# A change to a kernel

A Trainium2 kernel in raw Bass. Each change is traced through the code before it is run; then its result is given, and at the end why.

## The inputs

From the reference program:

~~~python
D_MODEL = 2048
BATCH = 1
SEQ = 256
DEPTH = 1
CHUNK = 64
N_META = 16
ATT_HEADS = 16
ATT_HEAD_DIM = 128
ATT_WIDTH = ATT_HEADS * ATT_HEAD_DIM
CONV_WIDTH = D_MODEL
CONV_GROUPS = 16
CONV_K = 3
Q_BLOCK = 128
EPS = 1e-6
_IN_SIZES = (ATT_WIDTH, ATT_WIDTH, ATT_WIDTH, ATT_HEADS, ATT_WIDTH,
             CONV_WIDTH, CONV_WIDTH, CONV_WIDTH, CONV_WIDTH, D_MODEL, D_MODEL)
N_IN = 4 * ATT_WIDTH + ATT_HEADS + 4 * CONV_WIDTH + 2 * D_MODEL
kernel_name = "fox_shortconv_gated_hybrid_block"
_drawn_inputs = setup_inputs
def setup_inputs(seed: int = 0) -> dict:
    key = jax.random.key(seed)
    ks = jax.random.split(key, 11)
    f32 = jnp.float32
    x = jax.random.normal(ks[0], (BATCH, SEQ, D_MODEL), f32)
    meta_tokens = jax.random.normal(ks[1], (N_META, D_MODEL), f32)
    norm_gain = 1.0 + 0.01 * jax.random.normal(ks[2], (DEPTH, D_MODEL), f32)
    w_in = jax.random.normal(ks[3], (DEPTH, D_MODEL, N_IN), f32) * D_MODEL ** -0.5
    b_f = (jnp.linspace(1.0, 6.0, ATT_HEADS, dtype=f32)[None, :]
           + 0.1 * jax.random.normal(ks[4], (DEPTH, ATT_HEADS), f32))
    conv_w = jax.random.normal(ks[5], (DEPTH, CONV_K, CONV_WIDTH), f32) * CONV_K ** -0.5
    w_att_o = jax.random.normal(ks[6], (DEPTH, ATT_WIDTH, D_MODEL), f32) * ATT_WIDTH ** -0.5
    w_conv_o = jax.random.normal(ks[7], (DEPTH, CONV_WIDTH, D_MODEL), f32) * CONV_WIDTH ** -0.5
    w_out = jax.random.normal(ks[8], (DEPTH, D_MODEL, D_MODEL), f32) * D_MODEL ** -0.5
    final_gain = 1.0 + 0.01 * jax.random.normal(ks[9], (D_MODEL,), f32)
    return {"x": x, "meta_tokens": meta_tokens, "norm_gain": norm_gain, "w_in": w_in,
            "b_f": b_f, "conv_w": conv_w, "w_att_o": w_att_o, "w_conv_o": w_conv_o,
            "w_out": w_out, "final_gain": final_gain}
def setup_inputs(seed=0):
    import zlib
    import numpy as np
    out = dict(_drawn_inputs(seed))
    spreads = {}
    factors = {}
    for name, (base, spread) in spreads.items():
        noise = np.random.default_rng([zlib.crc32(name.encode()), seed]).standard_normal(out[name].shape)
        drawn = base * np.exp(spread * noise) if base else spread * noise
        out[name] = __import__('jax').numpy.asarray(drawn.astype(out[name].dtype))
    for name, factor in factors.items():
        out[name] = (out[name] * factor).astype(out[name].dtype)
    return out
~~~

## The kernel

This version passes the check below. Parts that the changes do not touch are left out, as marked.

~~~python
from contextlib import ExitStack
import concourse.bass as bass
from concourse import mybir
F32 = mybir.dt.float32
F32R = mybir.dt.float32r
ALU = mybir.AluOpType
ACT = mybir.ActivationFunctionType
AX = mybir.AxisListType
P = 128
D = 2048
SEQ = 256
META = 16
# ... lines 13 to 19 left out
KT = D // P
PAIRS = KT // 2
# ... lines 22 to 27 left out
UNIT = 1024
RAW, RING, LEAD = 4, 8, 5
UK = 4
PER = KT // UK
N_CONV, N_F, N_ATT, N_OUT = 4 * PER, 2, 3 * PER, 2 * KT
CONV_UNITS = N_CONV * PAIRS
GROUPS, GROUP_COLS = 6, 1024
GROUP_UNITS = (CONV_UNITS - N_CONV) // GROUPS
STEPS = KT // 2
A_AFTER = (0, 1, 2, 3, 4, 5, 6, 7)
B_AFTER = (9, 10, 11, 12, 13, 14, 15, 16)
STEP_AFTER = A_AFTER + B_AFTER
GROUP_SLOTS = GROUP_UNITS + 2 * len(STEP_AFTER)
CONV_RING, QUADS = 5, 3
HOSTED = GROUPS * 2 * len(STEP_AFTER)
F_K, F_LO = 8, 2 * HEADS
# ... lines 44 to 63 stand in the diff
    found = []
    for first, stop in ((0, 8), (8, 12), (12, 16)):
        found += [(k, c) for c in range(2) for k in range(first, stop)]
# ... lines 67 to 73 stand in the diff
U_WC = U_F + N_F
U_ATT = U_WC + N_BRANCH
U_WA = U_ATT + N_ATT * PAIRS
# ... lines 77 to 82 stand in the diff
NAT = KT // NAT_K
K0 = META + P
# ... lines 85 to 87 left out
HI, LO = 0, 1
# ... lines 89 to 92 left out
FREE_A = {"conv": 1, "wc": 1 + 2 * PAIRS, "att": 1 + 2 * PAIRS + NB // 2,
# ... lines 94 to 103 left out
S1, S2, S3, S4 = range(4)
# ... lines 105 to 115 left out
def hi_slot(c):
    return (c - U_WIDE) % CONV_RING if c < U_WIDE else (c - U_WIDE + CONV_RING) % RING
def lo_slot(c):
    return (hi_slot(c) + 3) % RING
def slot_reused(c):
    return RING + c - (CONV_RING if c < U_WIDE else RING) + 1
# ... lines 122 to 131 left out
def sums_after(n):
# ... lines 133 to 135 left out
    found = []
    for step, after in enumerate(STEP_AFTER):
        before = STEP_AFTER[step - 1] if step > 0 else -3
# ... lines 139 to 145 left out
def sums_made(g, step, part):
    per = STEPS + 3 * STEPS
    return g * per + (step + 1 if step < STEPS else STEPS + 3 * (step - STEPS) + part + 1)
def hybrid_block(nc, x, meta_tokens, norm_gain, w_in, b_f, conv_w, w_att_o, w_conv_o, w_out,
                 final_gain, neg_c_dram, out):
    at, end = {}, {}
# ... lines 152 to 154 left out
        at[name] = base
# ... lines 156 to 165 left out
    def place(reg, name, shape, dtype=F32):
        t = nc.alloc_sbuf_tensor_at(name, shape, dtype, offset=at[reg])
        size = 4
        for s in shape[1:]:
            size *= s
        at[reg] += (size + 31) // 32 * 32
        assert at[reg] <= end[reg], name
        return t
# ... lines 174 to 182 left out
    merged = nc.alloc_sbuf_tensor_at("merged", [P, 2, HALF], F32, offset=merged_at)
# ... lines 184 to 197 left out
    w_raw = place("raw", "w_raw", [P, RAW, UNIT])
    spare_at = at["hi"] + CONV_RING * UNIT * 4
# ... lines 200 to 207 stand in the diff
    x_nat = place("o", "x_nat", [P, 2, D])
    meta_nat = place("o", "meta_nat", [META, D])
    square = place("m", "square", [P, 2, D])
    meta_t = place("m", "meta_t", [P, KT, META])
    p_at = at["p"]
# ... lines 213 to 227 left out
    conv.append(u_sb)
    conv_gated = conv[1]
    stage = [place("p", f"stage{n}", [P, HALF]) for n in range(3)]
    p5 = place("p", "p5", [P, HALF])
    sum_t1 = nc.alloc_sbuf_tensor_at("sum_t1", [P, 2, STEPS, P], F32, offset=o_at + KT * SEQ * 2)
# ... lines 233 to 239 stand in the diff
    f_l = place("m", "f_l", [HEADS, TOK])
    f_mn = place("m", "f_mn", [HEADS, TOK])
# ... lines 242 to 245 left out
    at["m"] = m_at
# ... lines 247 to 262 left out
    at["m"] = m_at
    m_hi = place("m", "m_hi", [P, KT, SEQ], F32R)
    gate_nat = nc.alloc_sbuf_tensor_at("gate_nat", [P, 2, HALF], F32,
# ... lines 266 to 272 stand in the diff
    x_res = place("h", "x_res", [P, 2, D])
    gain_b = place("h", "gain_b", [P, D])
    x_hi = place("h", "x_hi", [P, HALF], F32R)
    x_lo = place("h", "x_lo", [P, HALF], F32R)
# ... lines 277 to 281 left out
    with ExitStack() as ctx:
        ps = ctx.enter_context(nc.psum_tensor("ps", [P, 8, 512], F32))
        sem = lambda name: ctx.enter_context(nc.semaphore(name))
        x_landed = [[sem(f"x_landed{t}{c}") for c in range(2)] for t in range(2)]
        meta_landed = sem("meta_landed")
        warm = sem("warm")
# ... lines 288 to 293 stand in the diff
        w_first = sem("w_first")
        free = {A: sem("free_a"), B: sem("free_b"), C: sem("free_c"), E: sem("free_e")}
# ... lines 296 to 322 left out
        t_landed, t_stored = ([sem(f"{name}{n}") for n in range(2)] for name in ("t_landed", "t_stored"))
        t_summed = sem("t_summed")
        os_made, os_rounded, os_split = sem("os_made"), sem("os_rounded"), sem("os_split")
        os_stored, os_landed = sem("os_stored"), sem("os_landed")
        p_kept, c11_summed, u_kept, right_made = sem("p_kept"), sem("c11_summed"), sem("u_kept"), sem("right_made")
        kq_rounded, v_rounded, p_rounded = sem("kq_rounded"), sem("v_rounded"), sem("p_rounded")
        s_done, exp_done, v_turned, p_turned, pv_done = (
            sem("s_done"), sem("exp_done"), sem("v_turned"), sem("p_turned"), sem("pv_done"))
# ... lines 331 to 338 left out
            sem("y_added"), sem("y_ss"), sem("y_gained"), sem("y_var"), sem("y_rstd"))
        y_scaled = [sem("y_scaled_left"), sem("y_scaled_right")]
# ... lines 341 to 352 stand in the diff
        Y_PIECES = [(0, slice(0, UNIT)), (0, slice(UNIT, D)),
                    (1, slice(0, UNIT)), (1, slice(UNIT, UNIT + HALF)), (1, slice(UNIT + HALF, D))]
# ... lines 355 to 359 left out
        def y_bank(cols, t):
            return OUT_BANK[cols.start // UNIT] + 2 * t + cols.start % UNIT // HALF
# ... lines 362 to 365 left out
        def nat_unit(first, nb, j):
# ... lines 367 to 372 stand in the diff
            return (g * len(STEP_AFTER) + step) % QUADS
        def quad_fill(g, step):
            return ((g * len(STEP_AFTER) + step) // QUADS + 1) * 32
        def group_out(g, part):
            t, half = part // 2, part % 2
            col = g % 2 * GROUP_COLS + half * HALF
            return gates[g // 2, t * P:(t + 1) * P, col:col + HALF]
# ... lines 380 to 389 left out
        def f_weights(c):
            return w_hi[:, hi_slot(c), :].rearrange("p (k n) -> p k n", k=F_K)
# ... lines 392 to 405 stand in the diff
                sp.dma_start(t_quads[:, i % 2, :, :, :], w_att_k[:, 2 * i:2 * i + 2, UNIT:D].rearrange(
                    "p k (n c) -> p k n c", n=2)).then_inc(t_landed[i % 2], 16)
            def store_t(i):
                sp.wait_ge(t_summed, T_SUMS * (i + 1))
# ... lines 410 to 424 stand in the diff
                kind, first, *rest = WA_ORDER[n]
                if kind == "n":
                    j = rest[0]
                    load(None, 0, U_WA + n, w_att_k[:, j * NAT_K:(j + 1) * NAT_K, first * HALF:(first + 1) * HALF],
                         k=NAT_K)
                elif kind == "a":
# ... lines 431 to 433 left out
                else:
                    for made in (first,) if kind == "b" else (2 * first, 2 * first + 1):
                        sp.wait_ge(t_stored[made % 2], (made // 2 + 1) * 16)
                    if kind == "b":
                        load(None, 0, U_WA + n, t_dram[first, :, T4:T3 + 1, :], k=2)
                    else:
                        part = T1 if kind == "t1" else T2
# ... lines 441 to 447 left out
            def load_conv(n):
                if n >= RAW:
                    sp.wait_ge(w_split, RAW + conv_slot(n - RAW) + 1)
# ... lines 451 to 453 left out
                sp.dma_start(w_raw[:, n % RAW, :].rearrange("p (k n) -> p k n", k=UK),
                             w_in_k[:, rows, col:col + 2 * P]).then_inc(w_landed[n % RAW], 16)
            def load_quad(g, step):
                s = g * len(STEP_AFTER) + step
                if s >= QUADS:
                    before = divmod(s - QUADS, len(STEP_AFTER))
                    sp.wait_ge(w_split, RAW + step_slot(*before) + 2)
                q, k = quad(g, step), 2 * (step % STEPS)
                col = (COL_MC, COL_MA, COL_Z)[g // 2] + g % 2 * GROUP_COLS
                sp.dma_start(quads[:, q, 0, :], w_in_k[:, k, col:col + GROUP_COLS]).then_inc(quad_landed[q], 16)
# ... lines 464 to 468 left out
            for t in range(2):
                for c in range(2):
                    cols = slice(c * D // 2, (c + 1) * D // 2)
                    sp.dma_start(x_nat[:, t, cols], x[t * P:(t + 1) * P, cols]).then_inc(x_landed[t][c], 16)
            sp.dma_start(bf[:], b_f.rearrange("a h -> h a")).then_inc(bf_landed, 16)
# ... lines 474 to 491 left out
            sp.wait_ge(w_used, RING + U_OUT)
            sp.dma_start(x_res[:], x.rearrange("(t p) d -> p t d", p=P)).then_inc(x_res_landed, 16)
            sp.dma_start(gain_b[:], final_gain.partition_broadcast(P)).then_inc(gain_landed, 16)
            for t in range(2):
                for n in range(2):
                    for side in (1, 0)[:2 - max(n, t)]:
                        cols = slice(side * UNIT + n * HALF, side * UNIT + (n + 1) * HALF)
                        sp.wait_ge(y_scaled[side], 2 * t + n + 1)
                        sp.dma_start(out[t * P:(t + 1) * P, cols], y[:, t, cols]).then_inc(stored, 16)
            sp.wait_ge(stored, 7 * 16)
        @block.gpsimd
        def _(pool):
# ... lines 504 to 508 left out
            nc.gpsimd.affine_select(out=ident[:], in_=ident[:], pattern=[[-1, P]], compare_op=ALU.is_equal,
                                    fill=0.0, base=0, channel_multiplier=1).then_inc(consts, 1)
# ... lines 511 to 525 left out
            with pool.Fori(0, PAIRS) as i:
                pool.wait_ge(bias_landed, i * 16 + 16)
                pool.wait_ge(free[C], i * 3 + FREE_C["att"])
                for b in range(2):
# ... lines 530 to 539 stand in the diff
                                        ALU.pow).then_inc(y_rstd, 1)
# ... lines 541 to 553 stand in the diff
            act.dma_start(chan_rows[TAPS * KT:(TAPS + 1) * KT, :], norm_gain.rearrange("a (k p) -> (a k) p", p=P)
                          ).then_inc(rows_landed, 16)
# ... lines 556 to 569 left out
            nc.scalar.copy(h[:, HI, :, 0:META], meta_t[:]).then_inc(meta_rounded, 1)
# ... lines 571 to 590 left out
            def round_conv(n):
                c = conv_slot(n)
                act.wait_ge(w_landed[n % RAW], n // RAW * 16 + 16)
                act.wait_ge(w_used, slot_reused(c))
                nc.scalar.copy(w_hi[:, hi_slot(c), :], w_raw[:, n % RAW, :]).then_inc(w_rounded, 1)
            def round_step(g, step):
                c, q = step_slot(g, step), quad(g, step)
                if step < STEPS:
                    act.wait_ge(quad_landed[q], quad_fill(g, step))
                    act.wait_ge(w_used, slot_reused(c))
                    nc.scalar.copy(w_hi[:, hi_slot(c), :].rearrange("p (b n) -> p b n", b=2), quads[:, q, :, 0:HALF]
                                   ).then_inc(w_rounded, 1)
                    act.wait_ge(t_made, sums_made(g, step, 0))
                    act.wait_ge(w_used, slot_reused(c + 1))
                    nc.scalar.copy(w_hi[:, hi_slot(c + 1), 0:HALF], quads[:, q, 0, HALF:]).then_inc(w_rounded, 1)
                else:
                    act.wait_ge(t_made, sums_made(g, step, 1))
                    act.wait_ge(w_used, slot_reused(c))
# ... lines 609 to 690 left out
            act.wait_ge(w_used, RING + U_F + N_F)
            nc.scalar.copy(f_low[:], ps[F_LO:F_LO + HEADS, C, 0:TOK]).then_inc(f_act, 1)
# ... lines 693 to 698 left out
            def load_gate(which, nb, dst):
                act.dma_start(dst, gates[which].rearrange("(t p) n -> p t n", p=P)[:, :, nat_cols(nb)]
                              ).then_inc(gate_landed, 16)
            def make_gate(which, nb, dst):
                act.wait_ge(gate_landed, (which * NB + nb + 1) * 16)
                nc.scalar.activation(dst, dst, ACT.Sigmoid).then_inc(gate_made, 1)
            for nb in range(NB):
                for j in range(1, NAT + 1):
                    round_unit(None, 0, nat_unit(U_WC, nb, j) + LEAD)
                    if j == 1:
                        if nb > 0:
                            act.wait_ge(free[nat_bank(nb - 1)], FREE_A["wc"] + (nb - 1) // 2 + 1)
                        else:
                            for part in range(4):
                                act.wait_ge(gate_stored[part], 2 * 16)
# ... lines 714 to 717 left out
            for part in range(4):
                act.wait_ge(gate_stored[part], GROUPS * 16)
            def finish_pair(i, j):
# ... lines 721 to 737 left out
                    act.wait_ge(z_turned, i + 1)
                    nc.scalar.activation(gate[:], z_turned_ps(), ACT.Tanh, scale=0.5).then_inc(z_tanh, 1)
# ... lines 740 to 751 stand in the diff
                        act.wait_ge(bias_made, i + 1)
                        act.dma_start(neg_cb[:], neg_c_dram[i * 2:i * 2 + 2, :].partition_broadcast(P)
# ... lines 754 to 756 left out
                    if j == PER:
                        act.wait_ge(w_used, RING + U_ATT + i * N_ATT + j)
                        bank = att_bank(i, K_OF)
                        nc.scalar.copy(k_hi[:], ps[:, bank:bank + 2, 0:TOK]).then_inc(kq_rounded, 1)
                    if j == 2 * PER:
                        act.wait_ge(free[att_bank(i, Q_OF)], att_free(i, Q_OF) + 1)
                        nc.scalar.copy(q_hi[:], joined[:]).then_inc(kq_rounded, 1)
# ... lines 764 to 771 left out
                    if j == 3 * PER:
                        act.wait_ge(w_used, RING + U_ATT + i * N_ATT + j)
                        bank = att_bank(i, V_OF)
                        nc.scalar.copy(v_t[:], ps[:, bank:bank + 2, 0:2 * P])
                        nc.scalar.copy(v_tail_t[:], ps[:, bank:bank + 2, META:TOK].rearrange(
                            "p b (t n) -> p b t n", n=P)[:, :, :, P - META:P]).then_inc(free[bank], 1)
                    if i > 0 or j > 1:
                        round_unit(None, 0, U_ATT + i * N_ATT + j + LEAD_5)
            def round_m(nb):
                act.wait_ge(m_turned, nb + 1)
# ... lines 782 to 802 stand in the diff
                    nc.scalar.copy(left_c[:, 1, :], ps[:, P1_BANK, :]).then_inc(u_kept, 1)
                for nb, place in enumerate(M_ROUND):
                    if n == place:
# ... lines 806 to 811 stand in the diff
            nc.scalar.copy(x_hi[:], x_res[:, fold_t, fold_cols]).then_inc(x_rounded, 1)
            for n, (t, cols) in enumerate(Y_PIECES):
# ... lines 814 to 830 left out
        def _(dve):
            def split_unit(i, per, c):
                dve.wait_ge(w_rounded, count(i, per, c + 1))
                if i is None and U_F <= c < U_F + N_F:
                    nc.vector.tensor_tensor(f_weights(c)[:, :, F_LO:F_LO + HEADS], f_raw(c)[:, :, 0:HEADS],
# ... lines 836 to 842 stand in the diff
                                        AX.X, ALU.add).then_inc(free[bank], 1)
            dve.sem_inc(w_split, RAW)
            dve.sem_inc(w_used, RING)
            dve.wait_ge(meta_landed, 16)
            nc.vector.tensor_tensor_reduce(out=square_meta[:], in0=meta_nat[:], in1=meta_nat[:], scale=1.0,
                                           scalar=0.0, op0=ALU.mult, op1=ALU.add,
# ... lines 849 to 853 left out
            def mean_square(t):
                dve.wait_ge(ss_act, 2 * t + 2)
                dve.wait_ge(ss_dve, t + 2)
                nc.vector.scalar_tensor_tensor(out=var[:, t:t + 1], in0=sumsq[:, t, 1:2], scalar=1.0 / D,
                                               in1=sums[:, t:t + 1], op0=ALU.mult, op1=ALU.add).then_inc(var_done, 1)
# ... lines 859 to 862 left out
            def meta_gains():
                dve.wait_ge(chan_done, 1)
                dve.wait_ge(meta_rstd_turned, 1)
                nc.vector.tensor_tensor(meta_gain[:],
                                        ps[:, META_BANK + 1, P:P + META].unsqueeze(1).to_broadcast([P, KT, META]),
                                        chan[:, TAPS, :].unsqueeze(2).to_broadcast([P, KT, META]),
                                        ALU.mult).then_inc(meta_gained, 1)
            def scale_meta():
# ... lines 871 to 873 left out
                nc.vector.tensor_tensor(halves(meta_t[:]),
                                        ps[:, META_BANK:META_BANK + 2, 0:P].rearrange("p n (k m) -> p n k m", m=META),
                                        halves(meta_gain[:]), ALU.mult).then_inc(meta_scaled, 1)
            def split_meta():
                dve.wait_ge(meta_rounded, 1)
                nc.vector.tensor_tensor(h[:, LO, :, 0:META], meta_t[:], h[:, HI, :, 0:META].bitcast(F32),
                                        ALU.subtract).then_inc(meta_split, 1)
# ... lines 881 to 892 left out
            def split_first(c, j, parts):
                dve.wait_ge(w_rounded, c + 1)
# ... lines 895 to 933 left out
            def add_weights(g, step, part):
                q = quad(g, step)
                b11, b12, b21, b22 = (quads[:, q, k, n * HALF:(n + 1) * HALF] for k in range(2) for n in range(2))
# ... lines 937 to 975 left out
            a11, a12 = sum_t0[:, 0, :, :], sum_t0[:, 1, :, :]
            a21, a22 = sum_t1[:, 0, :, :], sum_t1[:, 1, :, :]
# ... lines 978 to 1093 left out
            nc.vector.tensor_tensor(f_nlog[:], f_l[:], f_mn[:], ALU.subtract).then_inc(f_dve, 1)
            dve.wait_ge(f_dve, 3)
            nc.vector.tensor_tensor_scan(out=neg_c[:], data0=f_one[:], data1=f_nlog[:], initial=0.0,
                                         op0=ALU.mult, op1=ALU.add).then_inc(f_dve, 1)
            for part in range(4):
                dve.wait_ge(gate_stored[part], GROUPS * 16)
            for nb in range(NB):
# ... lines 1101 to 1103 left out
                dve.wait_ge(w_used, RING + nat_unit(U_WC, nb + 1, 0))
# ... lines 1105 to 1107 left out
            def finish_pair(i, j):
# ... lines 1109 to 1124 left out
                if j == 5:
                    dve.wait_ge(z_tanh, i + 1)
                    nc.vector.scalar_tensor_tensor(out=gate[:], in0=gate[:], scalar=1.0, in1=z_turned_ps(),
                                                   op0=ALU.add, op1=ALU.mult).then_inc(free[C], 1)
                    dve.wait_ge(pv_done, i + 1)
# ... lines 1130 to 1132 left out
                    nc.vector.scalar_tensor_tensor(out=prod2[:], in0=joined[:], scalar=0.5, in1=gate[:],
                                                   op0=ALU.mult, op1=ALU.mult).then_inc(att_step, 1)
                if j == 6:
                    dve.wait_ge(o_rounded, PAIRS + i + 1)
                    nc.vector.tensor_tensor(o[:, LO, i * 2:i * 2 + 2, :], prod2[:],
                                            o[:, HI, i * 2:i * 2 + 2, :].bitcast(F32), ALU.subtract
# ... lines 1139 to 1157 stand in the diff
                if n == 0:
                    dve.wait_ge(t_landed[i % 2], (i // 2 + 1) * 16)
                    nc.vector.tensor_tensor(t(T3), b12, b22, ALU.add).then_inc(t_summed, 1)
# ... lines 1161 to 1168 left out
            for i in range(PAIRS):
                steps = i * ATT_STEPS
                for j in range(1, N_ATT + 1):
                    if i > 0:
                        finish_pair(i - 1, j)
# ... lines 1174 to 1180 stand in the diff
                        bank = att_bank(i, K_OF)
                        dve.wait_ge(kq_rounded, 2 * i + 1)
                        nc.vector.tensor_tensor(k_lo[:], ps[:, bank:bank + 2, 0:TOK], k_hi[:].bitcast(F32),
                                                ALU.subtract).then_inc(free[bank], 1)
                    if j == 2 * PER:
                        bank = att_bank(i, Q_OF)
                        dve.wait_ge(w_used, RING + U_ATT + i * N_ATT + j)
# ... lines 1188 to 1192 left out
                    if j == 10:
# ... lines 1194 to 1203 left out
                        nc.vector.tensor_scalar(nmax[:], smax[:], -1.0, None, ALU.mult).then_inc(att_step, 1)
# ... lines 1205 to 1222 left out
            def split_m(nb):
                dve.wait_ge(m_rounded, nb + 1)
                nc.vector.tensor_tensor(m_lo[:, m_tiles(nb), :], turned_m(nb), m_hi[:, m_tiles(nb), :].bitcast(F32),
                                        ALU.subtract).then_inc(m_split, 1)
# ... lines 1227 to 1229 left out
            def merge_whole(nb):
                bank = nat_bank(nb)
                dve.wait_ge(w_used, RING + U_WA + (LEFT_END, RIGHT_END)[nb] + 1)
                dve.wait_ge(gate_made, NB + nb + 1)
                if nb > 0:
# ... lines 1235 to 1241 stand in the diff
            def combine():
                dve.wait_ge(u_kept, 1)
                dve.wait_ge(p_kept, 2)
                u, v, c12, c22 = left_c[:, 1, :], left_c[:, 1, :], right_c[:, 0, :], right_c[:, 1, :]
# ... lines 1246 to 1250 left out
            def merge_products(nb):
                dve.wait_ge(gate_made, NB + nb + 1)
                dve.wait_ge(m_turned, nb)
# ... lines 1254 to 1264 stand in the diff
            def split_m(nb):
                dve.wait_ge(m_rounded, nb + 1)
# ... lines 1267 to 1274 stand in the diff
                                            ).then_inc(c11_summed, 1)
                if n == N_WA:
                    combine()
                for nb, place in enumerate(GATED):
# ... lines 1279 to 1324 left out
        def _(pe):
            def project(i, per, c, bank, src, part, kt0, blocks=2, k_in=UK,
                        before=None, after=None, pieces=None):
                if not pieces:
                    pe.wait_ge(w_split, count(i, per, RAW + c + 1))
# ... lines 1330 to 1391 left out
            ALL, REAL, CONV = slice(0, TOK), slice(META, TOK), slice(META - TAPS + 1, TOK)
# ... lines 1393 to 1418 left out
            def conv_unit(n):
# ... lines 1420 to 1423 left out
                part = CONV if j < 2 * PER else REAL
# ... lines 1425 to 1430 left out
            def strassen_step(g, step):
                c, s = step_slot(g, step), step % STEPS
                first, last_one = s == 0, s == STEPS - 1
                left, right = slice(0, HALF), slice(HALF, UNIT)
                one = lambda cols: (w_hi[:, hi_slot(c), cols], w_lo[:, lo_slot(c), cols])
                two = lambda cols: (w_hi[:, hi_slot(c + 1), cols], w_lo[:, lo_slot(c + 1), cols])
# ... lines 1437 to 1477 left out
            for j in range(PER):
                def before(k):
# ... lines 1480 to 1484 left out
                whole = (w_split, RAW + j + 1)
# ... lines 1486 to 1514 left out
            def finish_pair(i, j):
# ... lines 1516 to 1533 left out
                if j == 3:
# ... lines 1535 to 1549 left out
                    last.then_inc(pv_done, 1)
            for i in range(PAIRS):
                for j in range(N_ATT):
# ... lines 1553 to 1559 left out
                    if j == 9:
                        pe.wait_ge(q_split, i + 1)
                        pe.wait_ge(free[C], FREE_C["att"] + 3 * i)
                        for b in range(2):
                            for qs, keys, dst in ((slice(0, P), slice(0, K0), slice(0, K0)),
                                                  (slice(P, 2 * P), slice(0, TOK), slice(K0, SC))):
                                last = product(ps[:, C + b, dst], q_hi[:, b, qs], q_lo[:, b, qs],
                                               k_hi[:, b, keys], k_lo[:, b, keys])
                        last.then_inc(s_done, 1)
            def o_piece(k, t):
# ... lines 1570 to 1576 stand in the diff
                left, right = slice(0, HALF), slice(HALF, UNIT)
                w = lambda cols: (w_hi[:, hi_slot(c), cols], w_lo[:, lo_slot(c), cols])
                p1, p2, p5_, p7 = (ps[:, bank, :] for bank in (P1_BANK, P2_BANK, P5_BANK, P7_BANK))
                ends = lambda s: {"start": s == 0, "stop": s == STEPS - 1}
                more = lambda s: {"start": False, "stop": s == STEPS - 1, "resumed": True}
                if kind == "n":
                    if rest[0] == 0:
                        pe.wait_ge(free[nat_bank(first)], FREE_A["wa"])
                    if first == 0:
                        pe.wait_ge(o_split, PAIRS + rest[0] + 1)
                elif first == 0:
                    if kind == "a":
# ... lines 1589 to 1600 stand in the diff
                        k = rest[0] * NAT_K + kk
                        for t in range(2):
                            last = product(ps[:, nat_bank(first) + t, :], *o_piece(k, t),
                                           *w(slice(kk * HALF, (kk + 1) * HALF)), start=(k == 0), stop=(k == KT - 1))
                elif kind == "a":
# ... lines 1606 to 1619 left out
                last.then_inc(w_used, 1)
# ... lines 1621 to 1636 left out
            for u in range(N_OUT - RING):
# ... lines 1638 to 1641 left out
                if k == 0 and c == 1:
                    pe.wait_ge(m_split, NB)
                if k % (KT // NB) == 0:
                    pe.wait_ge(m_split, k // (KT // NB) + 1)
                pe.wait_ge(w_split, RAW + U_OUT + u + 1)
# ... lines 1647 to 1649 left out
                last.then_inc(w_used, 1)
# ... lines 1651 to 1669 left out
def kernel(**inputs):
# ... lines 1671 to 1675 left out
    for name in _INS:
# ... lines 1677 to 1680 left out
        args.append(nc.dram_tensor(f"in_{name}", a.shape, mybir.dt.from_np(a.dtype), kind="ExternalInput").ap())
# ... lines 1682 to 1686 left out
~~~

## The check

Each version is built for the chip and then run in the instruction-level simulator with its race detector on. The run must end, and the outputs must be finite and agree with the reference within bounds. A version can fail by a data race, a semaphore race, a deadlock, NaN or inf, wrong values, a read of memory that it has not written, or a refusal by the build. The simulator fills memory that was never written with NaN and refuses most reads of bytes that still belong to an earlier tile.

## Change 1, to the kernel above

~~~diff
--- before.py
+++ after.py
@@ -44,20 +44,19 @@
 N_BRANCH = 2 * KT
 NAT_UNITS = KT // 2
 def wa_order():
-    first, second = [], []
+    first = [("a", step) for step in range(STEPS)] + [("t1", two) for two in range(STEPS // 2)]
+    second = []
     for two in range(STEPS // 2):
-        first += [("a", 2 * two), ("a", 2 * two + 1), ("t1", two)]
         second += [("b", 2 * two), ("b", 2 * two + 1), ("t2", two), ("b22", two)]
     right = iter([("n", 1, j) for j in range(NAT_UNITS)])
     found = [("n", 0, j) for j in range(NAT_UNITS)]
     for n, unit in enumerate(first):
         found.append(unit)
-        if n % 3 == 2:
+        if n in (1, 3, 5, 7, 9, 11):
             found.append(next(right))
-    found.append(next(right))
     for n, unit in enumerate(second):
         found.append(unit)
-        if n in (2, 4, 6):
+        if n in (1, 4):
             found.append(next(right))
     return found
 def out_order():
@@ -67,7 +66,8 @@
     return found
 WA_ORDER, OUT_ORDER = wa_order(), out_order()
 N_WA = len(WA_ORDER)
-A_END = max(n for n, unit in enumerate(WA_ORDER) if unit[0] in ("a", "t1"))
+A_END = max(n for n, unit in enumerate(WA_ORDER) if unit[0] == "a")
+P5_END = max(n for n, unit in enumerate(WA_ORDER) if unit[0] == "t1")
 LEFT_END = WA_ORDER.index(("n", 0, NAT_UNITS - 1))
 RIGHT_END = WA_ORDER.index(("n", 1, NAT_UNITS - 1))
 U_F = CONV_UNITS + HOSTED
@@ -77,6 +77,10 @@
 U_OUT = U_WA + N_WA
 UNITS = U_OUT + N_OUT
 U_WIDE = U_OUT + 16
+MORE_RAW = 4
+U_RAW = (U_WA + 8 + RAW - 1) // RAW * RAW
+MORE_UNITS = (U_OUT + 10 - U_RAW) // (RAW + MORE_RAW) * (RAW + MORE_RAW)
+U_LESS = U_RAW + MORE_UNITS
 HALF = 512
 NB = D // HALF
 NAT_K = UNIT // HALF
@@ -200,8 +204,8 @@
     quads = nc.alloc_sbuf_tensor_at("quads", [P, QUADS, 2, GROUP_COLS], F32, offset=spare_at)
     t_quads = nc.alloc_sbuf_tensor_at("t_quads", [P, 2, 2, 2, HALF], F32, offset=spare_at)
     os_sum = nc.alloc_sbuf_tensor_at("os_sum", [P, 4, P], F32, offset=spare_at + 4 * UNIT * 4)
-    os_pair = nc.alloc_sbuf_tensor_at("os_pair", [P, 2, 4, P], F32R, offset=spare_at + 4 * UNIT * 4 + 4 * P * 4)
-    gate_wa = nc.alloc_sbuf_tensor_at("gate_wa", [P, NB, 2, HALF], F32, offset=spare_at)
+    w_more = nc.alloc_sbuf_tensor_at("w_more", [P, MORE_RAW, UNIT], F32, offset=spare_at)
+    gate_even = nc.alloc_sbuf_tensor_at("gate_even", [P, 2, HALF], F32, offset=spare_at + 4 * UNIT * 4 + 4 * P * 4)
     w_hi = place("hi", "w_hi", [P, RING, UNIT], F32R)
     w_lo = place("lo", "w_lo", [P, RING, UNIT], F32R)
     h_at, o_at, m_at = at["h"], at["o"], at["m"]
@@ -233,7 +237,7 @@
     sum_t0 = nc.alloc_sbuf_tensor_at("sum_t0", [P, 2, STEPS, P], F32, offset=o_at + KT * SEQ * 6)
     gates = nc.dram_tensor("gates_dram", (3, SEQ, D), F32, kind="Internal").ap()
     t_dram = nc.dram_tensor("t_dram", (STEPS, P, 4, HALF), F32, kind="Internal").ap()
-    os_dram = nc.dram_tensor("os_dram", (PAIRS - 1, P, 2 * 4 * P), F32, kind="Internal").ap()
+    os_dram = nc.dram_tensor("os_dram", (PAIRS - 1, P, 4 * P), F32, kind="Internal").ap()
     f_x = place("m", "f_x", [HEADS, TOK])
     f_na = place("m", "f_na", [HEADS, TOK])
     f_e = place("m", "f_e", [HEADS, TOK])
@@ -266,7 +270,9 @@
                                        offset=at["m"] + (KT - KT // NB) * SEQ * 4)
     m_lo = place("m", "m_lo", [P, KT, SEQ], F32R)
     at["h"], at["o"], at["p"] = h_at, o_at, p_at
-    os = place("h", "os", [P, STEPS, 2, 4, P], F32R)
+    os_hi = place("h", "os_hi", [P, STEPS, 4, P], F32R)
+    os_x = nc.alloc_sbuf_tensor_at("os_x", [P, STEPS, 4, P], F32, offset=at["h"])
+    os_lo = place("h", "os_lo", [P, STEPS, 4, P], F32R)
     left_c = place("h", "left_c", [P, 2, HALF])
     right_c = place("h", "right_c", [P, 2, HALF])
     at["h"] = h_at
@@ -288,6 +294,7 @@
         rows_landed = sem("rows_landed")
         bf_landed = sem("bf_landed")
         w_landed = [sem(f"w_landed{s}") for s in range(RAW)]
+        more_landed = [sem(f"more_landed{s}") for s in range(RAW + MORE_RAW)]
         w_rounded = sem("w_rounded")
         w_split = sem("w_split")
         w_used = sem("w_used")
@@ -341,12 +348,13 @@
         stored = sem("stored")
         block = ctx.enter_context(nc.Block())
         GATE_STEP = 6
-        GATE_STEPS = (3, 7, 11, 15)
+        GATE_STEPS = (3, 7, 12, RIGHT_END + 2)
+        OS_STEPS = (9, 11, 13, 15)
         T_SUMS = 4
         T2, T1, T4, T3 = range(4)
-        M_TURN = (LEFT_END + 3, RIGHT_END + 4, N_WA + 2, N_WA + 4)
-        M_ROUND = (LEFT_END + 4, RIGHT_END + 5, N_WA + 3, N_WA + 5)
-        GATED = (LEFT_END + 1, RIGHT_END + 1, N_WA, N_WA + 3)
+        M_TURN = (LEFT_END + 4, RIGHT_END + 4, N_WA + 3, N_WA + 5)
+        M_ROUND = (LEFT_END + 5, RIGHT_END + 5, N_WA + 4, N_WA + 6)
+        GATED = (LEFT_END + 1, RIGHT_END + 1, N_WA, N_WA + 4)
         CONV_STEPS = 4
         ATT_STEPS = 6
         LEAD_5 = LEAD - 1
@@ -367,6 +375,8 @@
             return first + nb * NAT + j
         def nat_bank(nb):
             return (A, B)[nb % 2]
+        def gate_of(nb):
+            return (gate_even, gate_nat)[nb % 2]
         def t_part(quad, n):
             return quad[:, n // 2, n % 2, :]
         def quad(g, step):
@@ -392,14 +402,27 @@
         def f_raw(c):
             landed = c - HOSTED
             return w_raw[:, landed % RAW, :].rearrange("p (k n) -> p k n", k=F_K)
+        def raw_unit(c):
+            n = (c - U_RAW) % (RAW + MORE_RAW)
+            return w_more[:, n, :] if U_RAW <= c < U_LESS and n < MORE_RAW else w_raw[:, c % RAW, :]
+        def landed(c):
+            if U_RAW <= c < U_LESS:
+                fill, n = divmod(c - U_RAW, RAW + MORE_RAW)
+                return more_landed[n], fill * 16 + 16
+            before = (HOSTED if c >= U_F else 0) + (MORE_UNITS if c >= U_LESS else 0)
+            return w_landed[c % RAW], (c - before) // RAW * 16 + 16
+        def raw_free(c):
+            return c + 1 - (MORE_RAW if U_RAW <= c < U_LESS else 0)
         def count(i, per, c):
             return c if i is None else i * per + c
         @block.sync
         def _(sp):
             def load(i, per, c, src, k=UK):
-                sp.wait_ge(w_split, count(i, per, c + 1))
-                dst = w_raw[:, c % RAW, :].rearrange("p (k n) -> p k n", k=k)
-                sp.dma_start(dst, src).then_inc(w_landed[c % RAW], 16)
+                sp.wait_ge(w_split, raw_free(c))
+                if c == U_RAW:
+                    for b in range(2):
+                        sp.wait_ge(t_stored[b], STEPS // 2 * 16)
+                sp.dma_start(raw_unit(c).rearrange("p (k n) -> p k n", k=k), src).then_inc(landed(c)[0], 16)
             def load_t(i):
                 if i > 1:
                     sp.wait_ge(t_stored[i % 2], i // 2 * 16)
@@ -410,15 +433,21 @@
                 sp.dma_start(t_dram[i], t_quads[:, i % 2, :, :, :].rearrange("p k n c -> p (k n) c")
                              ).then_inc(t_stored[i % 2], 16)
             def store_os(i):
-                sp.wait_ge(os_split, i + 1)
-                sp.dma_start(os_dram[i], os_pair[:].bitcast(F32).rearrange("p s n t -> p (s n t)")
-                             ).then_inc(os_stored, 16)
+                sp.wait_ge(os_made, 4 * (i + 1))
+                sp.dma_start(os_dram[i], os_sum[:].rearrange("p n t -> p (n t)")).then_inc(os_stored, 16)
+            def load_os():
+                sp.wait_ge(w_used, RING + U_WA)
+                sp.wait_ge(os_stored, (PAIRS - 1) * 16)
+                sp.dma_start(os_x[:, 0:PAIRS - 1, :, :].rearrange("p i n t -> p i (n t)"),
+                             os_dram.rearrange("i p x -> p i x")).then_inc(os_landed, 16)
             def beside(n):
                 i, j = divmod(n, N_ATT)
                 if j == 0 and 0 <= i - 1 < PAIRS:
                     load_t(i - 1)
-                if j == 8 and 0 <= i - 1 < PAIRS:
+                if j == (8 if i < PAIRS else 4) and 0 <= i - 1 < PAIRS:
                     store_t(i - 1)
+                if n == U_WA - U_ATT + 8:
+                    load_os()
                 if j == 7 and 0 <= i - 2 < PAIRS - 1:
                     store_os(i - 2)
             def load_wa(n):
@@ -530,10 +559,6 @@
                     nc.gpsimd.tensor_tensor(bias[:, b, 0:K0], mask[:, 0:K0], neg_cb[:, b, 0:K0], ALU.add)
                     last = nc.gpsimd.tensor_tensor(bias[:, b, K0:SC], mask[:, K0:SC], neg_cb[:, b, :], ALU.add)
                 last.then_inc(bias_made, 1)
-            pool.wait_ge(w_used, RING + U_WA)
-            pool.wait_ge(os_stored, (PAIRS - 1) * 16)
-            nc.gpsimd.dma_start(os[:, 0:PAIRS - 1, :, :, :].rearrange("p i s n t -> p i (s n t)"),
-                                os_dram.rearrange("i p x -> p i x")).then_inc(os_landed, 16)
             for t, n in enumerate(Y_LAST):
                 pool.wait_ge(y_var, n + 1)
                 nc.gpsimd.tensor_tensor(rstd[:, t:t + 1], y_mean[:, n:n + 1], minus_half[:, t:t + 1],
@@ -541,13 +566,12 @@
         @block.scalar
         def _(act):
             def round_unit(i, per, c):
-                landed = c - HOSTED if c >= U_F else c
-                act.wait_ge(w_landed[c % RAW], count(i, per // RAW * 16, landed // RAW * 16 + 16))
-                act.wait_ge(w_used, count(i, per, slot_reused(c)))
+                act.wait_ge(*landed(c))
+                act.wait_ge(w_used, slot_reused(c))
                 if i is None and U_F <= c < U_F + N_F:
                     nc.scalar.copy(f_weights(c)[:, :, 0:F_LO], f_raw(c)[:, :, 0:F_LO]).then_inc(w_rounded, 1)
                 else:
-                    nc.scalar.copy(w_hi[:, hi_slot(c), :], w_raw[:, c % RAW, :]).then_inc(w_rounded, 1)
+                    nc.scalar.copy(w_hi[:, hi_slot(c), :], raw_unit(c)).then_inc(w_rounded, 1)
             act.dma_start(meta_nat[:], meta_tokens).then_inc(meta_landed, 16)
             act.dma_start(chan_rows[0:TAPS * KT, :], conv_w.rearrange("t (k p) -> (t k) p", p=P)
                           ).then_inc(rows_landed, 16)
@@ -740,12 +764,6 @@
                 if j == 6:
                     act.wait_ge(att_step, (i + 1) * ATT_STEPS)
                     nc.scalar.copy(o[:, HI, i * 2:i * 2 + 2, :], prod2[:]).then_inc(o_rounded, 1)
-                if j == 8:
-                    act.wait_ge(os_made, (i + 1) * 4)
-                    if 0 < i < PAIRS - 1:
-                        act.wait_ge(os_stored, i * 16)
-                    dst = os_pair[:, HI, :, :] if i < PAIRS - 1 else os[:, i, HI, :, :]
-                    nc.scalar.copy(dst, os_sum[:]).then_inc(os_rounded, 1)
             for i in range(PAIRS):
                 for j in range(1, N_ATT + 1):
                     if j == 2:
@@ -782,21 +800,30 @@
                 nc.scalar.copy(m_hi[:, m_tiles(nb), :], turned_m(nb)).then_inc(m_rounded, 1)
             for n in range(1, UNITS - U_WA - LEAD_5):
                 c = U_WA + n + LEAD_5
-                if n <= 8:
+                if n <= 6:
                     finish_pair(PAIRS - 1, n)
-                if n == 3:
-                    for b in range(2):
-                        act.wait_ge(t_stored[b], STEPS // 2 * 16)
+                if n == GATE_STEPS[0]:
                     for part in range(4):
                         act.wait_ge(gate_stored[part], 4 * 16)
                 for nb, step in enumerate(GATE_STEPS):
                     if n == step:
-                        load_gate(1, nb, gate_wa[:, nb, :, :])
+                        if nb == 1:
+                            act.wait_ge(pv_done, PAIRS)
+                        if nb > 1:
+                            act.wait_ge(free[nat_bank(nb)], FREE_A["wa"] + 1)
+                        load_gate(1, nb, gate_of(nb)[:])
                     if n == step + GATE_STEP - 2:
-                        make_gate(1, nb, gate_wa[:, nb, :, :])
+                        make_gate(1, nb, gate_of(nb)[:])
+                for part, step in enumerate(OS_STEPS):
+                    if n == step:
+                        act.wait_ge(os_landed, 16)
+                        act.wait_ge(os_made, 4 * PAIRS)
+                        nc.scalar.copy(os_hi[:, :, part, :], os_x[:, :, part, :]).then_inc(os_rounded, 1)
                 if n == A_END + 1:
                     act.wait_ge(w_used, RING + U_WA + A_END + 1)
                     nc.scalar.copy(left_c[:, 0, :], ps[:, P1_BANK, :]).then_inc(p_kept, 1)
+                if n == P5_END + 1:
+                    act.wait_ge(w_used, RING + U_WA + P5_END + 1)
                     nc.scalar.copy(right_c[:, 1, :], ps[:, P5_BANK, :]).then_inc(p_kept, 1)
                 if n == N_WA:
                     act.wait_ge(w_used, RING + U_OUT)
@@ -806,6 +833,7 @@
                         round_m(nb)
                 if c == U_WIDE:
                     act.wait_ge(merged_made, NB)
+                    act.wait_ge(w_split, RAW + U_LESS)
                 round_unit(None, 0, c)
             act.wait_ge(x_res_landed, 16)
             nc.scalar.copy(ident_r[:], ident[:]).then_inc(x_rounded, 1)
@@ -836,7 +864,7 @@
                                             f_weights(c)[:, :, 0:HEADS].bitcast(F32), ALU.subtract
                                             ).then_inc(w_split, 1)
                 else:
-                    nc.vector.tensor_tensor(w_lo[:, lo_slot(c), :], w_raw[:, c % RAW, :],
+                    nc.vector.tensor_tensor(w_lo[:, lo_slot(c), :], raw_unit(c),
                                             w_hi[:, hi_slot(c), :].bitcast(F32), ALU.subtract).then_inc(w_split, 1)
             def join(bank, dst):
                 nc.vector.tensor_reduce(dst[:], ps[:, bank:bank + 2, :].rearrange("p b (s n) -> p b n s", n=SEQ),
@@ -1139,19 +1167,21 @@
                                             ).then_inc(o_split, 1)
                     a11, a12, a21, a22 = (prod2[:, k, t * P:(t + 1) * P] for t in range(2) for k in range(2))
                     sums = 4 * i
-                    nc.vector.tensor_tensor(os_sum[:, S1, :], a22, a21, ALU.subtract).then_inc(os_made, 1)
-                    nc.vector.tensor_tensor(os_sum[:, S3, :], a11, a21, ALU.subtract).then_inc(os_made, 1)
+                    if i < PAIRS - 1:
+                        four = os_sum[:]
+                        if i > 0:
+                            dve.wait_ge(os_stored, i * 16)
+                    else:
+                        four = os_x[:, i, :, :]
+                        dve.wait_ge(w_used, RING + U_WA)
+                    nc.vector.tensor_tensor(four[:, S1, :], a22, a21, ALU.subtract).then_inc(os_made, 1)
+                    nc.vector.tensor_tensor(four[:, S3, :], a11, a21, ALU.subtract).then_inc(os_made, 1)
                     dve.wait_ge(os_made, sums + 1)
-                    nc.vector.scalar_tensor_tensor(out=os_sum[:, S2, :], in0=os_sum[:, S1, :], scalar=-1.0, in1=a11,
+                    nc.vector.scalar_tensor_tensor(out=four[:, S2, :], in0=four[:, S1, :], scalar=-1.0, in1=a11,
                                                    op0=ALU.mult, op1=ALU.subtract).then_inc(os_made, 1)
                     dve.wait_ge(os_made, sums + 3)
-                    nc.vector.scalar_tensor_tensor(out=os_sum[:, S4, :], in0=a12, scalar=-1.0, in1=os_sum[:, S2, :],
+                    nc.vector.scalar_tensor_tensor(out=four[:, S4, :], in0=a12, scalar=-1.0, in1=four[:, S2, :],
                                                    op0=ALU.mult, op1=ALU.subtract).then_inc(os_made, 1)
-                if j == 9:
-                    whole = os_pair[:] if i < PAIRS - 1 else os[:, i, :, :, :]
-                    dve.wait_ge(os_rounded, i + 1)
-                    nc.vector.tensor_tensor(whole[:, LO, :, :], os_sum[:], whole[:, HI, :, :].bitcast(F32),
-                                            ALU.subtract).then_inc(os_split, 1)
             def sum_t(i, n):
                 t = lambda part: t_part(t_quads[:, i % 2, :, :, :], part)
                 b11, b12, b21, b22 = t(T2), t(T1), t(T4), t(T3)
@@ -1174,7 +1204,7 @@
                     if j == 7:
                         sum_t(i, 0)
                         sum_t(i, 1)
-                    if j == 11:
+                    if j == (11 if i < PAIRS - 1 else 7):
                         sum_t(i, 2)
                         sum_t(i, 3)
                     if j == PER:
@@ -1235,7 +1265,7 @@
                     dve.wait_ge(m_turned, nb)
                 else:
                     dve.wait_ge(os_made, 4 * PAIRS)
-                nc.vector.tensor_tensor(merged[:], ps[:, bank:bank + 2, :], gate_wa[:, nb, :, :], ALU.mult
+                nc.vector.tensor_tensor(merged[:], ps[:, bank:bank + 2, :], gate_of(nb)[:], ALU.mult
                                         ).then_inc(free[bank], 1)
                 dve.wait_ge(free[bank], FREE_A["wa"] + 1)
                 add_partial(nb)
@@ -1254,11 +1284,11 @@
                 if nb == 2:
                     dve.wait_ge(right_made, 4)
                     dve.wait_ge(c11_summed, 1)
-                    nc.vector.tensor_tensor(merged[:], left_c[:], gate_wa[:, nb, :, :], ALU.mult
+                    nc.vector.tensor_tensor(merged[:], left_c[:], gate_of(nb)[:], ALU.mult
                                             ).then_inc(right_made, 1)
                 else:
                     nc.vector.scalar_tensor_tensor(out=merged[:], in0=right_c[:], scalar=-1.0,
-                                                   in1=gate_wa[:, nb, :, :], op0=ALU.mult, op1=ALU.mult
+                                                   in1=gate_of(nb)[:], op0=ALU.mult, op1=ALU.mult
                                                    ).then_inc(right_made, 1)
                 dve.wait_ge(right_made, nb + 3)
                 add_partial(nb)
@@ -1267,8 +1297,13 @@
                 nc.vector.tensor_tensor(m_lo[:, m_tiles(nb), :], turned_m(nb), m_hi[:, m_tiles(nb), :].bitcast(F32),
                                         ALU.subtract).then_inc(m_split, 1)
             for n in range(1, UNITS - U_WA - LEAD_5):
-                if n <= 9:
+                if n <= 6:
                     finish_pair(PAIRS - 1, n)
+                for part, step in enumerate(OS_STEPS):
+                    if n == step:
+                        dve.wait_ge(os_rounded, part + 1)
+                        nc.vector.tensor_tensor(os_lo[:, :, part, :], os_x[:, :, part, :],
+                                                os_hi[:, :, part, :].bitcast(F32), ALU.subtract).then_inc(os_split, 1)
                 if n == A_END + 1:
                     dve.wait_ge(p_kept, 1)
                     nc.vector.tensor_tensor(left_c[:, 0, :], left_c[:, 0, :], ps[:, P2_BANK, :], ALU.add
@@ -1570,7 +1605,7 @@
                 toks = slice(t * P, (t + 1) * P)
                 return o[:, HI, k, toks], o[:, LO, k, toks]
             def os_piece(n, s):
-                return os[:, s, HI, n, :], os[:, s, LO, n, :]
+                return os_hi[:, s, n, :], os_lo[:, s, n, :]
             def branch_unit(n):
                 kind, first, *rest = WA_ORDER[n]
                 c = U_WA + n
@@ -1589,12 +1624,12 @@
                         pe.wait_ge(free[C], FREE_C["out"])
                         pe.wait_ge(free[E], FREE_E["out"])
                     elif kind == "t1":
-                        pe.wait_ge(os_landed, 16)
+                        pe.wait_ge(os_split, S1 + 1)
                     elif kind == "b":
                         pe.wait_ge(c11_summed, 1)
+                        pe.wait_ge(os_split, 4)
+                    elif kind == "b22":
                         pe.wait_ge(p_kept, 2)
-                if kind == "t1" and 2 * first + 2 == STEPS:
-                    pe.wait_ge(os_split, PAIRS)
                 pe.wait_ge(w_split, RAW + c + 1)
                 if kind == "n":
                     for kk in range(NAT_K):
~~~

### Trace

**Step 1, the hunks.**
- `wa_order`: all "a" units precede the "t1" units; right units sit at new places.
- `P5_END`: the place of the last "t1" unit; `MORE_RAW`, `U_RAW`, `MORE_UNITS`, `U_LESS`: new constants for a longer raw ring.
- `w_more` and `gate_even` replace `os_pair` and `gate_wa` at `spare_at`.
- `os_dram` holds one plane instead of two; `os` becomes `os_hi`, `os_x`, `os_lo`, the last two at one address.
- `more_landed`: eight new semaphores. `GATE_STEPS`, `OS_STEPS`, `M_TURN`, `M_ROUND`, `GATED` change.
- `load`, `round_unit`, `split_unit` go through `raw_unit`, `landed`, `raw_free`.
- `store_os` stores `os_sum`; `load_os` moves from the Pool queue to SP.
- ACT and DVE lose the per-pair rounding of sums; four steps of the last branch round and split them.
- `p_kept` is counted at two places; the PE waits for "t1", "b" and "b22" change.

**Step 2, constants.** CONV_UNITS is 128, HOSTED 192, U_F 320, U_WC 322, U_ATT 354, U_WA 450. The order has 8 left, 12 first, 16 second and 6+2 right units, so N_WA is 44 and all 8 `right` entries are drawn. U_OUT is 494, U_WIDE 510. U_RAW is 461//4*4 = 460, MORE_UNITS 44//8*8 = 40, U_LESS 500.
Positions: left 0–7; a0 8, a1 9, right 10, ..., a7 18, right 19, t1 at 20, 21, 23, 24, right at 22 and 25, b0 26, b1 27, right 28, t2 29, b22 30, b2 31, last right 32. So A_END = 18, P5_END = 24, RIGHT_END = 32.

**Step 3, is the ring of eight consistent?** Unit 460 has n = 0 and takes `w_more[0]`; 464 has n = 4 and takes `w_raw[0]`, last used by 456. `raw_free(464)` is 461 = RAW + 456 + 1, so unit 456 is split. A middle unit, 480, needs 472 split and lies in the same slot. At 500, `w_raw[0]` was last unit 496, and `raw_free` is 501 = RAW + 497. Counts: 459 waits (267//4)*16+16 = 67*16; 500 waits (268//4)*16+16 = 68*16, the next fill of slot 0, because 460–499 count on `more_landed`. Each slot's next load follows its split, so no two DMAs share a semaphore in flight. The ring holds.

**Step 4, bytes under `w_more` and `gate_even`.** `quads` spans 24 KiB from `spare_at`. `w_more` takes 0–16 KiB, as `t_quads` does; `os_sum` 16–18, `gate_even` 18–22. Does `w_more` meet `t_quads`? The first load there waits `t_stored[b]` for 64 on both; stores 0, 2, 4, 6 and 1, 3, 5, 7 give 64 each, and each store waited `t_summed`. At U_WIDE the wide slots enter this space: ACT waits `merged_made` NB and `w_split` RAW + 500, so every `w_more` reader and every `gate_even` reader is done.

**Step 5, can SP block itself?** `store_t(7)` now sits at n = 100 and waits `t_summed` 32, made by DVE in pair 7 at j = 7, moved there from 11. Taking n as SP's unit count past U_ATT (the call of `beside` is left out), t load 7 is at n = 96 and requires splits only through about 91; DVE at j = 6 has split past that with its lead of 4. `store_os(6)` at n = 103 precedes `load_os` at n = 104, and the old code also had an action at n = 104. `load_os` waits `w_used` 458, that is PE unit 449, which needs no later load. No cycle appears.

**Step 6, `os_sum` reuse.** DVE waits `os_stored` i*16 before pair i rewrites it; `store_os(i-1)` is issued at SP n = 12(i+1)+7, which needs splits to about +3, while DVE at j = 6 has split about +9. `store_os(i)` waits `os_made` 4(i+1), so stores go out one at a time and the count is unambiguous. `load_os` waits 7*16 before reading `os_dram`, as the Trainium skill requires for a DMA that reads another DMA's output.

**Step 7, `os_x` and `os_lo` at one address.** Old `os` was 32 KiB; `os_hi` plus `os_lo` are 16+16 KiB, so `left_c` stays. Rows 0–6 come by DMA after `w_used` RING+U_WA; row 7 comes from DVE after the same wait. ACT waits `os_landed` 16 and `os_made` 32 before copying; DVE waits `os_rounded` part+1 and subtracts with output exactly on its input. An exact overlap, two-input fp32: the skill gives `tensor_tensor` no 2-port mode, so its halved access order does not arise. Each part is rounded before that part is overwritten.

**Step 8, PE waits on the split.** "t1" at 20 waits `os_split` 1; it would be S1 by the named wait, with the product lines left out. "b" 0 at 26 waits all 4, made by DVE at 9, 11, 13, 15. ACT at 9 needs `os_made` 32, finished by DVE at n = 6. `finish_pair` stops at 6 because its j = 8 and 9 parts are gone.

**Step 9, P5 kept.** ACT at 25 waits unit 24, the last t1, then copies `P5_BANK`. "b" no longer waits `p_kept` 2; "b22" at 30 does. Does "b" write `P5_BANK`? Lines 1606 to 1619 are left out. T4 and T3 products fit `P2_BANK` and `P7_BANK`; `c11_summed` frees P2, and it follows `p_kept` 1, freeing P1 for t2. P3 on P5 matches the moved wait. Nothing printed contradicts this.

**Step 10, gates in two buffers.** Loads at 3, 7, 12, 34; sigmoids at 7, 11, 16, 38. At n = 7 the loop makes gate 0 before loading gate 1, so `gate_landed` has one DMA in flight. Gate 2 reuses `gate_even` after `free[A]` FREE_A["wa"]+1, incremented by merge 0's read at DVE 8. Gate 3 reuses `gate_nat` after `free[B]`, merge 1 at 33. Merges are at 8, 33, 44, 48, all after their sigmoids.
`gate_nat` lies on tiles 12–15 of `m_lo`; only `split_m(3)` writes there, after merge 3.
Does gate 1's load hit attention data in region "m"? It waits `pv_done` 8, which covers PE readers; ACT's j = 6 already waited `att_step` 48, after DVE's reads of `joined` and `gate`. Only `prod2`, still read by DVE for the sums, is not covered. Its place is in lines 174 to 182, left out.

**Step 11, turns at the end.** PE turns at 11, 36, 47, 49; ACT rounds at 12, 37, 48, 50. Merge 2 at 44 needs `m_turned` 2 from 36; merge 3 at 48 needs turn 3 at 47; turn 4 at 49 needs merge 3. PE's `m_split` NB wait comes at k = 0, c = 1, u = 8, position 52. DVE at 48 has split through about 51, enough for PE to reach 49. No cycle.

**Step 12, weighing.** Counts, ring slots and overlays close on printed lines. The riskiest new access is the first load into `w_more`, closed by `sp.wait_ge(t_stored[b], STEPS // 2 * 16)`. What remains is a possible race on `prod2` under `gate_nat` and the unseen banks of "b". The forecast is a pass.

Verdict before the run: it passes the check (chance of passing: 78 in 100).

### Result

The version passed the check. It also gave the right result on a Trainium2 chip.

## Why change 1 passed

A near version failed with a data race:

~~~text
RaceCondition: Single-core race (core 0)
WRITE(w_hi_77) without proper synchronization with prior op WRITE(w_more_75) that updates more_landed0 to 128, but this WRITE only waited on more_landed0 >= 112. The prior op is SDMA packets on HWDGE queue of SP (qSPDynamicHW) engines 0,1,2,3,4,5,6,7,8,9,10,11,12,13,14,15 (#545 on engine 0).
Prior Instruction I-1153 :  SP DMACopy wait:S[w_split]>=513 out=[dt.float32@w_more_75_set:[[4096, 128], [1, 1024]]] in=[dt.float32@in_w_out_set+2622464:[[2048, 128], [1, 1024]]] queue=qSPDynamicHW mode=Copy oob_is_err=True cce_op=AluOpType.bypass single_packet=False ant_dge_precooked=True  update:S[more_landed0]+=16
[cut]
~~~

From that version to this one:

~~~diff
--- before.py
+++ after.py
@@ -80,4 +80,6 @@
 MORE_RAW = 4
 U_RAW = (U_WA + 8 + RAW - 1) // RAW * RAW
+MORE_UNITS = (U_OUT + 10 - U_RAW) // (RAW + MORE_RAW) * (RAW + MORE_RAW)
+U_LESS = U_RAW + MORE_UNITS
 HALF = 512
 NB = D // HALF
@@ -403,14 +405,13 @@
         def raw_unit(c):
             n = (c - U_RAW) % (RAW + MORE_RAW)
-            if c < U_RAW or n >= MORE_RAW:
-                return w_raw[:, c % RAW, :]
-            return w_more[:, n, :]
+            return w_more[:, n, :] if U_RAW <= c < U_LESS and n < MORE_RAW else w_raw[:, c % RAW, :]
         def landed(c):
-            if c < U_RAW:
-                return w_landed[c % RAW], (c - HOSTED if c >= U_F else c) // RAW * 16 + 16
-            fill, n = divmod(c - U_RAW, RAW + MORE_RAW)
-            return more_landed[n], fill * 16 + 16
+            if U_RAW <= c < U_LESS:
+                fill, n = divmod(c - U_RAW, RAW + MORE_RAW)
+                return more_landed[n], fill * 16 + 16
+            before = (HOSTED if c >= U_F else 0) + (MORE_UNITS if c >= U_LESS else 0)
+            return w_landed[c % RAW], (c - before) // RAW * 16 + 16
         def raw_free(c):
-            return c + 1 - (MORE_RAW if c >= U_RAW else 0)
+            return c + 1 - (MORE_RAW if U_RAW <= c < U_LESS else 0)
         def count(i, per, c):
             return c if i is None else i * per + c
@@ -833,4 +834,5 @@
                 if c == U_WIDE:
                     act.wait_ge(merged_made, NB)
+                    act.wait_ge(w_split, RAW + U_LESS)
                 round_unit(None, 0, c)
             act.wait_ge(x_res_landed, 16)
~~~

The weak place is the end of the longer raw ring: `w_more` starts at `spare_at`, which is hi slot 5, and unit `U_WIDE` = 510 is the first to be rounded into that slot, over `w_more[0]`.

In this version `raw_unit` uses `w_more` only for `U_RAW <= c < U_LESS`, that is 460 to 499. The last fill of `w_more[0]` is unit 492, and units from 500 go to `w_raw`. Before 510, ACT waits `merged_made` and `act.wait_ge(w_split, RAW + U_LESS)`, so units through 499 have landed and been read.

The near version had no upper end. Unit 516 is fill 7 of n = 0: its `raw_free` is 513 and `more_landed0` reaches 7*16+16 = 128, as I-1153 shows. Its source offset 2622464 is row 1280, column 1024, which is k = 10, c = 1, output unit 22, again 516. The `w_hi` writer had waited only for 112, unit 508; its id is cut, but it is likely unit 510. Nothing orders that write with the DMA, which needs only units through 508 split.

The rule, that an engine's write after an SP DMA's write to the same bytes needs a wait between them, comes from the message; that a DMA has landed only at its full count comes from the skill's DMA page.

The trace in hindsight. The forecast was right. 

Steps 3 and 4 decided it: units 460–499 alone use the wider ring, and ACT waits `RAW + U_LESS` before the wide slots. Step 12 named the first load into `w_more` as riskiest; the near run broke at the other end, which step 4 had closed.

Steps 5, 8, 9 and 10 leaned on left-out lines: where `beside` is called, which sums "t1" reads, which banks "b" writes, and where `prod2` lies. The pass shows no race there in the simulator, and the chip result shows no wrong value; the place of `prod2` stays unprinted.

To carry over. When a load ring is widened into bytes that a later phase takes back, find the last unit loaded there and check that the first write of the later phase waits until that unit has landed and been read, at the ring's end as well as at its start.
